# A change to a kernel

A Trainium2 kernel in raw Bass. Each change is traced through the code before it is run; then its result is given, and at the end why.

## The inputs

From the reference program:

~~~python
D_MODEL = 1024
BATCH = 1
SEQ = 256
DEPTH = 2
GRID_W = 64
CTX_LEN = 256
HEAD_DIM = 64
MIX_WIDTH = D_MODEL
N_MIX_HEADS = MIX_WIDTH // HEAD_DIM
N_DIR = 2
RET_HEADS = N_MIX_HEADS // 4
RET_WIDTH = RET_HEADS * HEAD_DIM
RET_CHUNK = 128
GDN_HEADS = N_MIX_HEADS // 4
GDN_WIDTH = GDN_HEADS * HEAD_DIM
GDN_CHUNK = 64
GDN_CONV = 5
SWA_HEADS = N_MIX_HEADS - RET_HEADS - GDN_HEADS
SWA_KV_HEADS = SWA_HEADS // 4
SWA_GROUP = SWA_HEADS // SWA_KV_HEADS
SWA_WIDTH = SWA_HEADS * HEAD_DIM
SWA_KV_WIDTH = SWA_KV_HEADS * HEAD_DIM
WINDOW = 128
ATTN_BLOCK = 128
ROPE_BASE = 10000.0
RET_COLS = 4 * RET_WIDTH
GDN_COLS = 4 * GDN_WIDTH + 2 * N_DIR * GDN_HEADS
SWA_COLS = SWA_WIDTH + 2 * SWA_KV_WIDTH
IN_COLS = RET_COLS + GDN_COLS + SWA_COLS
DENSE_FF = 2816
N_EXPERTS = 8
TOP_K = 2
EXPERT_FF = 3584
MOE_BLOCK = 128
N_DENSE_LAYERS = (DEPTH + 1) // 2
N_MOE_LAYERS = DEPTH // 2
EPS = 1e-6
kernel_name = 'hybrid_retention_deltanet_swa_moe_dit'
~~~

The reference program's inputs, by name, type and shape:

~~~text
x: float32 [1, 256, 1024]
c: float32 [1, 1024]
ctx: float32 [1, 256, 1024]
c_ctx: float32 [1024]
ada_w: float32 [2, 1024, 6144]
ada_b: float32 [2, 6144]
norm1_g: float32 [2, 1024]
w_in: float32 [2, 1024, 2832]
ret_decay: float32 [2, 2, 4]
ret_gn_g: float32 [2, 256]
gdn_conv_w: float32 [2, 5, 768]
gdn_a_log: float32 [2, 2, 4]
gdn_dt_bias: float32 [2, 2, 4]
gdn_norm_g: float32 [2, 64]
swa_sink: float32 [2, 8]
w_out: float32 [2, 1024, 1024]
norm2_g: float32 [2, 1024]
ffn_w1: float32 [1, 1024, 2816]
ffn_w3: float32 [1, 1024, 2816]
ffn_w2: float32 [1, 2816, 1024]
router_w: float32 [1, 1024, 8]
moe_w1: float32 [1, 8, 1024, 3584]
moe_w3: float32 [1, 8, 1024, 3584]
moe_w2: float32 [1, 8, 3584, 1024]
final_g: float32 [1024]
~~~

## The kernel

This version passes the check below. Parts that the changes do not touch are left out, as marked.

~~~python
from contextlib import ExitStack
import numpy as np
import concourse.bass as bass
from concourse import mybir
F32 = mybir.dt.float32
I32 = mybir.dt.int32
ALU = mybir.AluOpType
ACT = mybir.ActivationFunctionType
AX_X = mybir.AxisListType.X
P = 128
D = 1024
DT = D // P
CTX = 256
LAT = 256
TOK = CTX + LAT
# ... lines 16 to 58 left out
def const_table():
# ... lines 60 to 77 left out
    put("neg0", in_chunk(np.where(col >= row, 0.0, NEG)))
    put("neg1", in_chunk(np.where(col <= row, 0.0, NEG)))
# ... lines 80 to 84 left out
    kept = [(col // b == row // b) & np.where(row // b % 2 == 0, row >= col, row <= col) for b in LEVELS[1:]]
# ... lines 86 to 91 left out
    put("band", np.where(np.abs(i - j) <= 128, 0.0, NEG))
# ... lines 93 to 95 left out
    ang = np.where(f[:, None] < 16, (n // 64)[None, :], (n % 64)[None, :]).astype(np.float32) * inv[f % 16][:, None]
    put("cos", np.cos(ang))
    put("sin", np.sin(ang) * np.where(r % 64 < 32, -1.0, 1.0)[:, None])
# ... lines 99 to 110 left out
        self.sems, self.count, self.at = {}, {}, {}
# ... lines 112 to 115 left out
    def mark(self, name, key, n=1):
        self.count[name] = self.count.get(name, 0) + n
        assert (name, key) not in self.at, (name, key)
        self.at[name, key] = self.count[name]
        return self.sem(name), n
    def when(self, name, key):
        if self.known is None:
            return self.sem(name), 1
        return self.sem(name), self.known.at[name, key]
    def note(self, name, key, value):
        assert (name, key) not in self.at, (name, key)
        self.at[name, key] = value
    def noted(self, name, key, default):
        return self.at.get((name, key), default) if self.known is None else self.known.at[name, key]
def build(nc, A, out, ctab, known):
    ctx = ExitStack()
    with ctx:
        L = Ledger(nc, ctx, known)
        mark, when = L.mark, L.when
        def sb(name, n, dt=F32):
            return ctx.enter_context(nc.sbuf_tensor(name, [P, n], dt))
# ... lines 137 to 140 left out
        oT = hT
# ... lines 142 to 153 left out
        psum = [ctx.enter_context(nc.psum_tensor(f"bank{i}", [P, 512], F32)) for i in range(8)]
# ... lines 155 to 168 left out
        carve.at = SLOT
# ... lines 170 to 178 left out
        carve.at = 0
# ... lines 180 to 222 left out
        def smk(h, part):
            return grp(smask2 if h // 2 else arena, 2 * part + h % 2)
# ... lines 225 to 229 left out
        def so_key(l, m):
            return ("so", l, m // 2 if l else m)
# ... lines 232 to 247 left out
        def blocks(f):
            v = slot(where["up", f]).rearrange("p (h k w m n) -> p h k w m n", h=2, k=4, w=2, m=2)
# ... lines 250 to 254 left out
        def down_block(half, p):
            n = FF_PARTS[half][1] - FF_PARTS[half][0]
            v = slot(where["down", half, p])[:, 0:n * 2 * P].rearrange("p (k j i n) -> p k j i n", j=2, i=2, n=P)
# ... lines 258 to 345 left out
        where = {}
        def load(key, s, pieces):
            loads.append((key, s, pieces))
            where[key] = s
        def wtile(ap, c0, n):
            return ap[:, c0:c0 + n].rearrange("(k p) n -> p k n", p=P)
        def kslot(s, n=512):
            return slot(s)[:, 0:DT * n].rearrange("p (k n) -> p k n", k=DT)
        def first_ada(s):
            return slot(s).rearrange("p (k n) -> p k n", k=4)
        def load_ada(l, n, s):
            load(("ada", l, n), s, [(kslot(s), wtile(A["ada_w"][l], n * 512, 512))])
        for l in range(2):
# ... lines 359 to 364 left out
            for n, (name, c0) in enumerate((("gqk", 1024), ("gvz", 1536), ("kvab", None), ("sq", 2064),
                                            ("rqk", 0), ("rvg", 512))):
                at = (2, 1, 0, 2, 0, 0)[n] if l else n % 3
                v = kslot(at)
# ... lines 369 to 376 left out
            for n in range(2):
                load(("wo", l, n), n, [(kslot(n), wtile(A["w_out"][l], n * 512, 512))])
            if l == 0:
                s = 3
                for half, (f0, f1) in enumerate(FF_PARTS):
                    for f in range(f0, f1, 2):
                        v = kslot(s)
# ... lines 384 to 397 left out
        (moe_sel_ready, moe_gathered, moe_rows_ready, moe_spread, moe_spread_ready, moe_silu_ready,
         moe_hid_ready, moe_turned, moe_hidT_ready, moe_y_ready, moe_scattered, moe_added, ints_ready,
         out_stored, moe_picks, rows_stored, index_picked, index_summed, index_ready, rows_fetched1, rows_fetched2) = [
             ctx.enter_context(nc.semaphore(n)) for n in (
# ... lines 402 to 449 left out
        def both_halves(b, m):
            return psum[b][:, 0:m * 2 * P].rearrange("p (g a n) -> p g a n", a=2, n=P)
# ... lines 452 to 456 left out
        def open_bank(pe, key, b):
            if uses[b]:
                pe.wait_ge(L.sem(f"bank_read{b}"), uses[b])
            uses[b] += 1
            L.note("bank", key, b)
            L.note("turn", key, uses[b])
            return psum[b]
        def filled(key):
            return mark(f"bank_full{L.at['bank', key]}", key)
        def bank(key):
            return psum[L.noted("bank", key, 0)]
        def full(key):
            return when(f"bank_full{L.noted('bank', key, 0)}", key)
        def read(key):
            assert key not in was_read, key
            was_read.add(key)
            return L.sem(f"bank_read{L.noted('bank', key, 0)}"), 1
        def drained(key):
            return L.sem(f"bank_read{L.noted('bank', key, 0)}"), L.noted("turn", key, 1)
        def weights(key):
            return when(f"slot_full{where[key]}", key)
        def fill_frees(key, product):
            L.note("released", key, (f"bank_full{L.at['bank', product]}", product))
        def stepper(eng, name):
            sem = L.sem(name)
# ... lines 482 to 489 left out
        def _(sp):
# ... lines 491 to 495 left out
            for key, s, pieces in loads:
# ... lines 497 to 499 left out
                if s in held:
                    sp.wait_ge(*when(*L.noted("released", held[s], ("bank_full0", "-"))))
                if key in SUMS_LEAVE:
                    sp.wait_ge(*when(*L.noted("released", SUMS_LEAVE[key], ("bank_full0", "-"))))
# ... lines 504 to 510 left out
            def expert(u, e):
# ... lines 512 to 518 left out
                for n, (kind, c, b) in order:
                    s = moe_slot(u, n)
                    if first_item and n < HALVES:
# ... lines 522 to 526 left out
                        if s // 2 in held:
                            sp.wait_ge(*when(*L.noted("released", held[s // 2], ("bank_full0", "-"))))
# ... lines 529 to 565 left out
        def _(pe):
            rot = [0]
            ada_bank = [None]
            def product(key, banks=range(8)):
                banks = [b for b in banks if b != ada_bank[0]]
                rot[0] += 1
                return open_bank(pe, key, banks[rot[0] % len(banks)])
            def mm(o, w, x, start=True, stop=True):
                return nc.tensor.matmul(o, w, x, start=start, stop=stop)
# ... lines 575 to 581 left out
            def ada_first():
# ... lines 583 to 585 left out
                if i == 0:
                    open_bank(pe, key, 5)
                if i % 2 == 0:
                    pe.wait_ge(*weights(piece))
                for c in range(4):
                    ins = mm(psum[5][32 * c:32 * c + 32, :], condv[:, 4 * half + c, 6 - 2 * j:38 - 2 * j],
                             first_ada(where[piece])[:, c, i % 2 * 512:(i % 2 + 1) * 512], i == 0, i == 7)
# ... lines 593 to 595 left out
                elif i % 2:
                    ins.then_inc(*mark("ada_slot_used", piece))
                    L.note("released", piece, ("ada_slot_used", piece))
            def ada(count):
                for _ in range(count):
# ... lines 601 to 608 left out
                    if (j, half) == (0, 0):
                        open_bank(pe, key, 5)
                    if half == 0:
                        pe.wait_ge(*weights(("ada", l, n)))
                    for c in range(4):
                        k = 4 * half + c
                        ins = mm(psum[5][32 * c:32 * c + 32, :], condv[:, k, 6 - 2 * j:38 - 2 * j],
                                 kslot(where["ada", l, n])[:, k, :], (j, half) == (0, 0), (j, half) == (3, 1))
                    if half:
                        if j < 3:
                            ins.then_inc(*mark("ada_slot_used", (l, n)))
                            L.note("released", ("ada", l, n), ("ada_slot_used", (l, n)))
# ... lines 621 to 629 left out
            def raw_logits():
                pe.wait_ge(*when("router_scaled", 0))
                o = product("raw")
                for half in range(2):
                    for j in range(4):
                        k = 4 * half + j
                        pe.wait_ge(*drained(("wo", 1, k)))
# ... lines 637 to 662 left out
            def by_channel(key, w, c, x, lo=0, n=None, ks=range(DT), banks=range(8)):
                o = product(key, banks)
                for k in ks:
                    if n is not None:
                        pe.wait_ge(*when("mod", (n, k)))
                    ins = mm(o[:, lo:TOK], w[:, k, c * P:(c + 1) * P], x[:, k, lo:TOK], k == ks[0], k == ks[-1])
# ... lines 669 to 675 left out
            def late_half():
# ... lines 677 to 680 left out
                if half == 0:
                    pe.wait_ge(*weights(source))
                    open_bank(pe, key, (5, 7)[i % 2])
                o, w = psum[L.at["bank", key]], kslot(where[source])
# ... lines 685 to 693 left out
            def project(l):
                if l:
                    project_by_half()
                for name in ("kvab", "sq", "rqk", "rvg") if l else ("gqk", "gvz", "kvab", "sq", "rqk", "rvg"):
# ... lines 698 to 701 left out
                    pe.wait_ge(*weights((name, l)))
                    w = kslot(where[name, l])
# ... lines 704 to 728 left out
            def window(l):
# ... lines 730 to 751 left out
                def values(j):
                    m, t = pairs[j]
                    key = so_key(l, m)
                    if t == pairs[0][1] and not (l and m % 2):
                        open_bank(pe, key, 6 if l else 6 + m % 2)
                    o = psum[L.at["bank", key]]
# ... lines 758 to 797 left out
            def retention_scores(l, i, part):
                if (i, part) == (0, 0):
# ... lines 800 to 803 left out
                o = [product(("rs", l, 2 * i + p, part), range(6)) for p in range(2)]
                qs = slice(0, CTX) if part == 2 else slice(CTX, TOK)
                for j in range(2):
                    kt = j if part != 1 else 2 + j
                    for p in range(2):
                        hp = slice(p * HD, p * HD + HD)
                        ins = mm(o[p][:, j * 256:(j + 1) * 256], rqk[hp, 2 + i, kt * P:(kt + 1) * P], rqk[hp, i, qs])
                        if j:
                            ins.then_inc(*filled(("rs", l, 2 * i + p, part)))
            def retention(l):
                parts, lo = (2 if l else 3), needed(l)
                def values(i):
                    key = ("ro", l, i)
                    o = open_bank(pe, key, 6 + i)
                    for h in (2 * i, 2 * i + 1):
                        for part in range(parts):
                            pe.wait_ge(*drained(("rs", l, h, part)))
# ... lines 821 to 833 left out
                for part in range(parts):
                    if l == 0:
                        ada(1)
                    retention_scores(l, 1, part)
# ... lines 838 to 845 left out
                    mm(product(("rmean", l, i), range(6))[:, lo:TOK], const("centre"), oraw2[i][:, lo:TOK])\
                        .then_inc(*filled(("rmean", l, i)))
                if l == 0:
                    ada(2)
                head_scale("r", l, osq2, range(6))
            def head_scale(which, l, squared, banks):
                tiles = range(needed(l) // P, TT)
                o = product((which + "var", l), banks)
                for i in range(2):
                    pe.wait_ge(*when("head_square", (which, l, i)))
                    for t in tiles:
                        at = (2 * t + i) * 2
                        ins = mm(o[:, at:at + 2], squared[i][:, t * P:(t + 1) * P], const("head2"))
                ins.then_inc(*filled((which + "var", l)))
                if which == "g" and l == 0:
                    out_project_early(0)
                pe.wait_ge(*when("head_inverse", (which, l)))
                for i in range(2):
                    o = product((which + "scale", l, i), banks)
                    for t in tiles:
                        for q in range(2):
                            ins = mm(o[q * HD:(q + 1) * HD, t * P:(t + 1) * P],
                                     hroot[:, t, i, q:q + 1].to_broadcast([P, HD]), ident)
                    ins.then_inc(*filled((which + "scale", l, i)))
                if which == "g" and l == 0:
                    out_project_early(1)
            def delta_prepare(l):
                for c in range(6):
                    pe.wait_ge(*when("conv_silu", (l, c)))
                for t in range(TT):
                    for part, cs in enumerate((range(4), range(4, 6))):
                        key = ("ct", l, t, part)
                        o = product(key)
                        for j, c in enumerate(cs):
                            ins = turn(o[:, j * P:(j + 1) * P], acc2[:, c, t * P:(t + 1) * P])
# ... lines 881 to 886 stand in the diff
                    o = product(key)
                    for j in range(4):
                        ins = turn(o[:, j * P:(j + 1) * P], tok[:, t, j * P:(j + 1) * P])
                    ins.then_inc(*filled(key))
                if l == 0:
                    ada(1)
            def between(l, n, part):
# ... lines 894 to 916 stand in the diff
                RS = range(4) if l else range(5)
                def head(x, h):
                    return x[:, h * CHUNK:(h + 1) * CHUNK]
                for t, d in BOTH:
                    key = ("kq", l, d, t)
                    pe.wait_ge(*when(f"kbqd{d}", (l, t)))
                    o = product(key, R6)
                    for j in range(4):
                        ins = turn(o[:, j * P:(j + 1) * P], kbuf(d, t)[:, j * P:(j + 1) * P])
                    ins.then_inc(*filled(key))
                    key = ("dec", l, d, t)
                    o = product(key, R6)
                    for h in range(4):
                        at = 16 * d + 4 * t + h
                        for cs in CHUNKS:
                            ins = mm(o[cs, h * CHUNK:(h + 1) * CHUNK], gl[:, at:at + 1].to_broadcast([P, CHUNK]),
                                     const(f"incl{d}")[:, cs])
                    ins.then_inc(*filled(key))
                for t in range(TT):
                    if l == 0 and t:
                        ada(1)
                    for d in range(2):
                        pe.wait_ge(*drained(("kq", l, d, t)))
                    keys = [("kkqk", l, t, p) for p in range(2)]
                    o = [product(key, R6) for key in keys]
                    parts = 1 if l and t < 2 else 2
                    for a in range(parts):
                        for i in range(2):
                            for c in range(2):
                                ts = slice(t * P + c * CHUNK, t * P + (c + 1) * CHUNK)
                                for p in range(2):
                                    hp = slice(p * HD, p * HD + HD)
                                    if a:
                                        ins = mm(o[p][CHUNKS[c], 256 + i * CHUNK:256 + (i + 1) * CHUNK],
                                                 qkT[hp, 2 + i, ts], qkT[hp, i, ts])
                                    else:
                                        ins = mm(o[p][CHUNKS[c], 0:256].rearrange("p (d i n) -> p d i n", d=2, i=2)[:, :, i, :],
                                                 qkT[hp, 2 + i, ts], gBetas(t, i, c)[hp])
                                    if (a, i, c) == (parts - 1, 1, 1):
                                        ins.then_inc(*filled(keys[p]))
                if l == 0:
                    ada(1)
                def by_chunk(key, products):
                    o = product(key, R6)
                    for at, a, b in products:
                        for h in range(4):
                            for cs in CHUNKS:
                                ins = mm(o[cs, at + h * CHUNK:at + (h + 1) * CHUNK], head(a, h)[cs, :], b(h)[cs, :])
# ... lines 965 to 970 stand in the diff
                for v in range(1, 6):
                    for t in range(TT):
                        pe.wait_ge(*when("MT", (l, v, t)))
                        pe.wait_ge(*when("halves", (l, v, t)))
                        by_chunk(("P1", l, v, t), ((0, gMT(v, t), heads(gEF(t)[:, 0:256])),))
                    for t in range(TT):
                        pe.wait_ge(*drained(("P1", l, v, t)))
                        p1, ff = grp(gP1[0], t, 256), gEF(t)[:, 256:512]
                        by_chunk(("TB", l, v, t), ((0, ff, heads(p1)), (256, p1, heads(ff)))[v == 5:])
                for d in range(2):
                    w = [product(("w", l, d, c), R6) for c in range(2)]
                    for t in range(TT):
                        pe.wait_ge(*when("inverse", (l, t)))
                        pe.wait_ge(*when("rhs", (l, d, t)))
                        for i in range(2):
                            for c, cs in enumerate(CHUNKS):
                                for p in range(2):
                                    h = 2 * i + p
                                    at = t * P + i * CHUNK
                                    ins = mm(w[c][p * HD:p * HD + HD, at:at + CHUNK],
                                             grp(gRW[d], t, 256)[cs, h * HD:h * HD + HD], head(gTT(d, t), h)[cs, :])
                                    if (t, i, p) == (TT - 1, 1, 1):
                                        ins.then_inc(*filled(("w", l, d, c)))
                for j in range(4):
                    u = product(("u", l, j), R6)
                    for h in range(4):
                        hs = slice(h * HD, h * HD + HD)
                        for half in range(2):
                            for d in range(2):
                                t, c = steps(d)[2 * j + half]
                                cs = CHUNKS[c]
                                at = half * 256 + h * HD
                                ins = mm(u[cs, at:at + HD], head(gTT(d, t), h)[cs, :], grp(gRU[d], t, 256)[cs, hs])
# ... lines 1004 to 1007 left out
                for n in range(8):
# ... lines 1009 to 1027 left out
                    for d, (t, c) in enumerate(at_step):
                        if l and t < 2:
                            continue
                        if n % 2 == 0:
                            open_bank(pe, ("go", l, d, t), 6 + d)
                        elif d == 0:
                            pe.wait_ge(*when("from_vnew", (l, n - 1)))
                        for i in range(2):
                            at = i * P + c * CHUNK
                            for p in range(2):
                                hp = slice(p * HD, p * HD + HD)
                                ins = mm(psum[6 + d][hp, at:at + CHUNK], states[hp, d, i, :],
# ... lines 1040 to 1048 left out
                    for i in range(2):
                        for d, (t, c) in enumerate(at_step):
                            cs = CHUNKS[c]
                            for p in range(2):
                                hs = slice((2 * i + p) * HD, (2 * i + p + 1) * HD)
                                ins = mm(o[d][p * HD:p * HD + HD, i * HD:(i + 1) * HD], grp(gKD[d], t, 256)[cs, hs],
                                         vnew[cs, hs])
# ... lines 1056 to 1059 left out
                    for i in range(2):
                        for d, (t, c) in enumerate(at_step):
                            if l and t < 2:
                                continue
                            cs = CHUNKS[c]
                            at = i * P + c * CHUNK
                            for p in range(2):
                                h = 2 * i + p
                                ins = mm(psum[6 + d][p * HD:p * HD + HD, at:at + CHUNK],
                                         vnew[cs, h * HD:h * HD + HD], head(gAtt(d, t), h)[cs, :], False, i == 1)
# ... lines 1070 to 1077 left out
            def out_project_early(m):
                if m == 0:
                    for i in range(2):
                        pe.wait_ge(*when("ret_out", (0, i)))
                    for i in range(4):
                        pe.wait_ge(*drained(("so", 0, i)))
                    pe.wait_ge(*weights(("wo", 0, 0)))
                o = open_bank(pe, ("wo", 0, m), 6 + m)
                for k in (0, 1, 4, 5, 6, 7):
                    mm(o[:, :], kslot(where["wo", 0, 0])[:, k, m * P:(m + 1) * P], oT[:, k, :], k == 0, False)
            def out_project(l, lo):
                for i in range(2):
                    pe.wait_ge(*when("mixed", (l, i)))
                for n in range(2):
                    pe.wait_ge(*weights(("wo", l, n)))
                    for c in range(4):
                        m = 4 * n + c
                        if l == 0 and m < EARLY:
                            for k in (2, 3):
                                ins = mm(psum[L.at["bank", ("wo", 0, m)]][:, :], kslot(where["wo", 0, 0])[:, k, m * P:(m + 1) * P], oT[:, k, :], False, k == 3)
                            ins.then_inc(*filled(("wo", 0, m)))
                            continue
                        by_channel(("wo", l, 4 * n + c), kslot(where["wo", l, n]), c, oT, lo,
                                   ks=(2, 3) if l else range(DT))
                    fill_frees(("wo", l, n), ("wo", l, 4 * n + 3))
# ... lines 1103 to 1118 left out
            def out_project_by_half():
                pe.wait_ge(*weights(("wo", 0, 1)))
                w = kslot(where["wo", 0, 1])
                for name, cols in (("woc", slice(0, CTX)), ("wo", slice(CTX, TOK))):
                    for c in range(4):
                        key = (name, 0, 4 + c)
                        o = product(key)
                        for k in range(DT):
                            ins = mm(o[:, cols], w[:, k, c * P:(c + 1) * P], oT[:, k, cols], k == 0, k == DT - 1)
                        ins.then_inc(*filled(key))
                        if key == ("wo", 0, 4):
                            squares_sum(1, ("ss_ctx", 1), when("added_ctx", (1, DT - 1)), (0, 1))
                        if key == ("wo", 0, 5):
                            spread_root(("rstd_ctx", 1), when("root_ctx", 1), (0, 1))
                fill_frees(("wo", 0, 1), ("wo", 0, 7))
# ... lines 1134 to 1147 left out
            def project_by_half():
                pe.wait_ge(*weights(("gqk", 1)))
                w = [kslot(where[name, 1]) for name in ("gqk", "gvz")]
                def channel(c, cols, ks=range(DT)):
                    o = psum[L.at["bank", ("gc", 1, c)]]
                    for k in ks:
# ... lines 1154 to 1168 left out
                pe.wait_ge(*weights(("gvz", 1)))
# ... lines 1170 to 1178 left out
            def ffn():
                for half, (f0, f1) in enumerate(FF_PARTS):
                    for f in range(f0, f1, 2):
                        pe.wait_ge(*weights(("up", f)))
# ... lines 1183 to 1225 left out
                    for p in range(DT // 2):
                        pe.wait_ge(*weights(("down", half, p)))
# ... lines 1228 to 1233 left out
                        def down(name, a, x, ks=range(n)):
                            key = (name, (half, p))
                            if ks[0] == 0:
                                product(key)
                            o = psum[L.at["bank", key]]
                            for k in ks:
                                ins = mm(o[:, 0:CTX], a[:, k, :], x(k), k == 0, k == n - 1)
                            if ks[-1] == n - 1:
# ... lines 1242 to 1270 left out
            def full_here(key):
                return L.sem(f"bank_full{L.at['bank', key]}"), L.at[f"bank_full{L.at['bank', key]}", key]
# ... lines 1273 to 1329 left out
            for b in range(8):
                pe.wait_ge(L.sem(f"bank_read{b}"), uses[b])
# ... lines 1332 to 1334 left out
            def gather(u):
                n = GROUP * groups(u)
                for q in range(2):
                    for j in range(4):
                        for t in range(2):
                            ins = mm(psum[q][:, j * P:j * P + n],
# ... lines 1341 to 1343 left out
            def turn_fetched(u):
                n = GROUP * groups(u)
                pe.wait_ge((rows_fetched2, rows_fetched1)[u % 2], 16 * ((u + 1) // 2))
                for q in range(2):
                    for j in range(4):
                        ins = turn(psum[q][:, j * P:j * P + n],
                                   fetched(u)[0:n, (4 * q + j) * P:(4 * q + j + 1) * P], n)
                    ins.then_inc(moe_gathered, 1)
            def index_sums():
                pe.wait_ge(index_picked, 2 * (EXPERTS - 1))
                for col in range(1, EXPERTS):
                    for t in range(2):
                        ins = mm(psum[7][:, col - 1:col], index_pick(col, t), const("token")[:, t:t + 1], t == 0, t == 1)
                ins.then_inc(index_summed, 1)
            def scatter(u):
# ... lines 1359 to 1361 left out
                for g in range(G):
                    for half in range(2):
                        for j in range(4):
                            rows_of = slice(GROUP * j, GROUP * j + GROUP)
                            ins = mm(psum[4 + j][:, half * 256:(half + 1) * 256],
# ... lines 1367 to 1369 left out
            def item(u, deferred):
                G = groups(u)
                cs, at0 = chunks_of(u), chunks_before(u)
                first_item = type(u) is int and u == 0
                order = {k: n for n, k in enumerate(stream(cs))}
# ... lines 1375 to 1378 left out
                def up(kind, c):
                    bank0 = 0 if kind == "w1" else 2
                    n = width(c)
                    for b in parts(c):
                        nk = DT // len(parts(c))
                        w = piece(kind, c, b).rearrange("p (k n) -> p k n", k=nk)
                        for g in range(G):
                            o = psum[bank0 + g * n // 512]
# ... lines 1387 to 1394 left out
                def up_both(c, bs):
                    n = width(c)
                    for b in bs:
                        w = piece("w13", c, b).rearrange("p (k a n) -> p k a n", k=2, a=2)
                        for g in range(G):
                            at = g * 2 * n % 512
                            o = psum[g * 2 * n // 512][:, at:at + 2 * n].rearrange("p (a n) -> p a n", a=2)
# ... lines 1402 to 1408 left out
                def gate_up(i):
# ... lines 1410 to 1413 left out
                    up("w1", cs[i])
                def lin_up(i):
                    if i or not first_item:
                        pe.wait_ge(moe_hid_ready, at0 + i)
                    up("w3", cs[i])
                def turn_hidden(i):
# ... lines 1420 to 1424 left out
                    if i == len(cs) // 2:
                        pe.wait_ge(moe_spread_ready, u + 1)
                    for x in range(G * width(cs[i]) // P):
                        ins = turn(psum[4 + x // 4][:, x % 4 * P:(x % 4 + 1) * P], hid[:, x * P:(x + 1) * P])
                    ins.then_inc(moe_turned, 1)
                def down(i):
                    c = cs[i]
# ... lines 1432 to 1435 left out
                    for b in parts(c):
                        w = piece("w2", c, b).rearrange("p (q n) -> p q n", q=2)
                        for q in range(2):
                            j, x = divmod(2 * b + q, per)
                            for g in range(G):
                                at = (g * per + x) * P + j * GROUP
                                for s in range(4):
                                    ins = mm(psum[6 + g // 2][GROUP * s:GROUP * (s + 1), g % 2 * 256:(g % 2 + 1) * 256],
                                             mhT[:, at:at + GROUP], w[:, q, s * 256:(s + 1) * 256],
                                             (i, b, q) == (0, 0, 0) and g % 2 == 0,
                                             (i, b, q) == (len(cs) - 1, parts(c)[-1], 1) and (g % 2 == 1 or g == G - 1))
                        ins.then_inc(moe_used, 1)
                def turn_spread():
                    pe.wait_ge(moe_sel_ready, u + 2)
                    for x in range(2 * G):
                        g, t = divmod(x, 2)
                        ins = turn(psum[4 + x // 4][:, x % 4 * P:(x % 4 + 1) * P],
                                   wpick[:, (t * 4 + g) * P:(t * 4 + g + 1) * P])
                    ins.then_inc(moe_spread, 1)
                n, mid = len(cs), len(cs) // 2
# ... lines 1456 to 1461 left out
                for i in range(1, n):
# ... lines 1463 to 1466 left out
                    if joint(cs[i]):
                        pe.wait_ge(moe_silu_ready, at0 + i)
                        up_both(cs[i], (0, 1))
                        turn_hidden(i - 1)
                        up_both(cs[i], (2, 3))
# ... lines 1472 to 1497 left out
            for q in range(2):
                pe.wait_ge(*when("final_rows", q))
                for t in range(2):
                    key = ("out", t, q)
                    o = open_bank(pe, key, 2 * t + q)
# ... lines 1503 to 1506 left out
        def _(act):
# ... lines 1508 to 1553 left out
            def norm(n, lo=0):
# ... lines 1555 to 1557 left out
                for k in range(DT - 2 if n == 2 else 0, DT):
                    if n == 4:
                        act.wait_ge(*when("final_residual", k))
                    else:
                        act.wait_ge(*drained(("x", k) if n == 0 else ("wo", l, k)) if n != 2 else when("down_done", (1, k // 2)))
# ... lines 1563 to 1579 left out
            def norm_by_half():
# ... lines 1581 to 1585 left out
                def square_latents(k):
                    square(k, lat_cols, drained(("wo", 0, k)), "square_lat", (1, k))
# ... lines 1588 to 1591 left out
                for k in range(4):
                    square(k, slice(0, TOK), drained(("wo", 0, k)), "square", (1, k))
# ... lines 1594 to 1685 left out
            def window(l):
# ... lines 1687 to 1693 left out
                def out_tile(m):
                    key = so_key(l, m)
# ... lines 1696 to 1698 left out
                    if l:
                        fn(oT[:, 3 + m:5 + m, CTX:TOK], bank(key)[:, :].rearrange("p (c n) -> p c n", c=2), ACT.Copy)\
                            .then_inc(*read(key))
                    else:
                        fn(oT[:, 4 + m, :], bank(key)[:, :], ACT.Copy).then_inc(*read(key))
# ... lines 1704 to 1812 left out
            def delta_finish(l):
# ... lines 1814 to 1816 left out
                for i in range(2):
                    fn((tmpA, tmpB)[i][:, lo:TOK], oT[:, 2 + i, lo:TOK], ACT.Square)\
# ... lines 1819 to 1892 left out
            def rows_out(u):
                n = GROUP * groups(u)
                for q in range(2):
                    act.wait_ge(moe_gathered, u * 2 + (q + 1))
                    fn(hg[:, 4 * q:4 * q + 4, 0:n], psum[q][:, :].rearrange("p (k n) -> p k n", k=4)[:, :, 0:n],
                       ACT.Copy).then_inc(moe_rows_ready, 1)
            def item(u):
                G = groups(u)
                def two_banks(dst, b, n, f):
                    for at in range(0, n, 512):
                        ins = fn(dst[:, at:min(n, at + 512)], psum[b + at // 512][:, 0:min(n - at, 512)], f)
                    return ins
                cs, at0 = chunks_of(u), chunks_before(u)
                def silu(i):
                    act.wait_ge(moe_used, done_at(u, "w1", cs[i]))
                    if i or not (type(u) is int and u == 0):
                        act.wait_ge(moe_turned, at0 + i)
                    if joint(cs[i]):
# ... lines 1911 to 1916 left out
                    two_banks(hid, 0, G * width(cs[i]), ACT.Silu).then_inc(moe_silu_ready, 1)
                def turned(i):
                    act.wait_ge(moe_turned, at0 + (i + 1))
                    two_banks(mhT, 4, G * width(cs[i]), ACT.Copy).then_inc(moe_hidT_ready, 1)
# ... lines 1921 to 1923 left out
                n, mid = len(cs), len(cs) // 2
# ... lines 1925 to 1956 left out
        def _(dve):
# ... lines 1958 to 2159 left out
            def retention(l):
# ... lines 2161 to 2166 left out
                def masked(h, part):
                    key = ("rs", l, h, part)
                    dve.wait_ge(*full(key))
                    v.scalar_tensor_tensor(out=smk(h, part), in0=bank(key)[:, :], scalar=SCALE,
                                           in1=dec(h)[:, 0:512] if part == 0 else dec(h)[:, 512:1024],
# ... lines 2172 to 2184 left out
                for i in range(2):
                    for part in range(2 if l else 3):
                        masked(2 * i, part)
                        masked(2 * i + 1, part)
# ... lines 2189 to 2193 left out
                for i in range(2):
                    dve.wait_ge(*when("head_square", ("r", l, i)))
                    dve.wait_ge(*(when("late_gates", l) if l else drained(("rg", l, i))))
                    (v.scalar_tensor_tensor(
                        out=oT[:, i, cols], in0=bank(("rmean", l, i))[:, cols],
                        scalar=VEC[l][:, V_RETG + i:V_RETG + i + 1], in1=rgate[:, i, cols],
                        op0=ALU.mult, op1=ALU.mult)).then_inc(*read(("rmean", l, i)))
                head_inverse("r", l, 0, "ret_out")
            def head_inverse(which, l, base, name):
# ... lines 2203 to 2206 left out
                for i in range(2):
# ... lines 2208 to 2211 left out
                    o = oT[:, base + i, cols]
# ... lines 2213 to 2230 left out
                settle()
                for t in range(TT):
                    dve.wait_ge(*drained(("ct", l, t, 0)))
                    x = tok[:, t, 0:512].rearrange("p (h n) -> p h n", n=HD)
                    v.tensor_tensor(x, x, ssq[:, 8 * t:8 * t + 8].unsqueeze(2).broadcast_to([P, 8, HD]), ALU.mult)\
                        .then_inc(*mark("qk_unit", (l, t)))
            def scaled(dst, src, f, at):
                return v.tensor_tensor(dst.rearrange("p (h n) -> p h n", h=4), src.rearrange("p (h n) -> p h n", h=4),
                                       f[:, at:at + 4].unsqueeze(2).broadcast_to([P, 4, HD]), ALU.mult)
            def delta(l):
                def beta_keys(t):
                    at = 16 + 4 * t
                    if t >= 2:
                        dve.wait_ge(*full(("kq", l, 1, t - 2)))
                    dve.wait_ge(*when("qk_unit", (l, t)))
                    step(scaled(kbuf(1, t)[:, 0:256], tok[:, t, 256:512], beta, at))
                    scaled(kbuf(1, t)[:, 256:512], tok[:, t, 0:256], gex, at).then_inc(*mark("kbqd1", (l, t)))
                beta_keys(0)
                beta_keys(1)
                for t, d in BOTH:
                    key = ("dec", l, d, t)
                    at = 16 * d + 4 * t
                    dve.wait_ge(*full(key))
                    v.tensor_tensor(grp(gP1[d], t, 256).rearrange("p (h n) -> p h n", h=4),
# ... lines 2255 to 2260 stand in the diff
                    for d in range(2):
                        dve.wait_ge(*when("decay_ready", (l, d, t)))
                    parts = 1 if l and t < 2 else 2
                    for p in range(2):
                        key = ("kkqk", l, t, p)
                        dve.wait_ge(*full(key))
                        for d in range(2):
                            decays = grp(gP1[d], t, 256).rearrange("p (i q n) -> p i q n", i=2, q=2)[:, :, p, :]
                            products = bank(key)[:, 128:384] if d else bank(key)[:, 0:512]
                            ins = v.tensor_tensor(
                                grp(gAA[d], t).rearrange("p (a i q n) -> p a i q n", a=2, i=2, q=2)[:, 0:parts, :, p, :],
                                products.rearrange("p (a x) -> p a x", a=2)[:, 0:parts, 0:P]
                                .rearrange("p a (i n) -> p a i n", i=2),
                                decays.unsqueeze(1).broadcast_to([P, parts, 2, CHUNK]), ALU.mult)
                            if d == 0:
                                step(ins)
                        ins.then_inc(*read(key))
                    for p in range(2):
                        dve.wait_ge(*drained(("kkqk", l, t, p)))
                    v.tensor_tensor(gAT(0, t), gAT(0, t), gAT(1, t), ALU.add).then_inc(*mark("both_keys", (l, t)))
                for t in range(TT):
                    dve.wait_ge(*when("MT", (l, 0, t)))
                    v.tensor_tensor(gS(t)[:, 256:512].rearrange("p (h n) -> p h n", h=4),
                                    const("eye").unsqueeze(1).broadcast_to([P, 4, CHUNK]),
                                    gMT(0, t).rearrange("p (h n) -> p h n", h=4), ALU.subtract)\
                        .then_inc(*mark("ST_first", (l, t)))
                def halves(lv, t):
                    v.tensor_tensor(gEF(t).rearrange("p (x n) -> p x n", n=CHUNK), gS(t).rearrange("p (x n) -> p x n", n=CHUNK),
                                    const("keep", lv - 1).unsqueeze(1).broadcast_to([P, 8, CHUNK]), ALU.mult)\
                        .then_inc(*mark("halves", (l, lv, t)))
                for t in range(TT):
                    dve.wait_ge(*when("ST_first", (l, t)))
                    dve.wait_ge(*drained(("T0", l, t)))
                    halves(1, t)
                for lv in range(1, 6):
                    cols = slice(256 if lv == 5 else 0, 512)
                    for t in range(TT):
                        key = ("TB", l, lv, t)
                        dve.wait_ge(*full(key))
                        x = gS(t)[:, cols]
                        v.tensor_tensor(x, x, bank(key)[:, cols], ALU.subtract).then_inc(*read(key))
                        dve.wait_ge(*drained(key))
                        if lv < 5:
                            halves(lv + 1, t)
                            continue
                        v.tensor_tensor(gEF(t).rearrange("p (d h n) -> p d h n", d=2, h=4),
                                        gS(t)[:, 256:512].rearrange("p (h n) -> p h n", h=4).unsqueeze(1)
                                        .broadcast_to([P, 2, 4, CHUNK]),
# ... lines 2309 to 2314 stand in the diff
                for n in range(8):
                    at_step = [steps(d)[n] for d in range(2)]
                    dve.wait_ge(*drained(("u", l, n // 2)))
                    for p in range(2):
                        key = ("vn", l, n, p)
                        dve.wait_ge(*full(key))
                        v.tensor_tensor(by_parity[:, :, p, :], gU(n).rearrange("p (i q n) -> p i q n", i=2, q=2)[:, :, p, :],
                                        bank(key)[:, 0:P].rearrange("p (i n) -> p i n", i=2), ALU.subtract)\
                            .then_inc(*read(key))
                    for d in range(2):
                        dve.wait_ge(*(drained(("su", l, d, n - 1)) if n else when("state_zero", l)))
                    v.tensor_tensor(decayed, states, step_decay(n), ALU.mult).then_inc(*mark("state_decayed", (l, n)))
                    dve.wait_ge(*when("state_decayed", (l, n)))
                    for d in range(2):
                        key = ("su", l, d, n)
                        dve.wait_ge(*full(key))
                        v.tensor_tensor(states[:, d], decayed[:, d],
                                        bank(key)[:, 0:P].rearrange("p (i n) -> p i n", i=2), ALU.add)\
                            .then_inc(*read(key))
                    for d, (t, c) in enumerate(at_step):
                        if n % 2 == 0 or l and t < 2:
                            continue
                        key = ("go", l, d, t)
                        dve.wait_ge(*full(key))
                        o = oT[:, 2:4, t * P:(t + 1) * P]
                        b = bank(key)[:, 0:256].rearrange("p (i n) -> p i n", i=2)
                        if n in (1, 5):
                            v.tensor_copy(o, b).then_inc(*read(key))
# ... lines 2343 to 2350 stand in the diff
                for d in range(2):
                    for n in ((7,) if l else (3, 7)):
                        dve.wait_ge(*drained(("go", l, d, steps(d)[n][0])))
                v.tensor_copy(mx[:, 2:3], gcs[:, 0:1]).then_inc(*mark("delta_out", l))
                for i in range(2):
                    o = oT[:, 2 + i, lo:TOK]
                    dve.wait_ge(*when("head_square", ("g", l, i)))
                    dve.wait_ge(*(when("late_gates", l) if l else drained(("z", l, i))))
                    step(v.scalar_tensor_tensor(out=o, in0=o, scalar=VEC[l][:, V_GDNG:V_GDNG + 1], in1=zgate[:, i, lo:TOK],
                                                op0=ALU.mult, op1=ALU.mult))
                settle()
                head_inverse("g", l, 2, "mixed")
            def residual(l, key, k, gate, lo):
                dve.wait_ge(*full(key))
                for cols, s in halves(lo):
                    ins = v.scalar_tensor_tensor(out=xT[:, k, cols], in0=bank(key)[:, cols],
                                                 scalar=modv[l][:, gate + k, s:s + 1], in1=xT[:, k, cols],
                                                 op0=ALU.mult, op1=ALU.add)
                    if s:
                        step(ins)
                ins.then_inc(*read(key))
            def add_half(n, k, cols, name):
                first = 4 if n == 1 else 6
                dve.wait_ge(*when("square_" + name, (n, k)))
# ... lines 2375 to 2381 left out
            def norm_by_half():
                ctx_cols, lat_cols = slice(0, CTX), slice(CTX, TOK)
                for k in range(4):
                    residual(0, ("wo", 0, k), k, 16, 0)
# ... lines 2386 to 2394 left out
                residual_half(("wo", 0, 4), 4, lat_cols, 0)
# ... lines 2396 to 2398 left out
                residual_half(("wo", 0, 5), 5, lat_cols, 0)
# ... lines 2400 to 2406 left out
                for k in (6, 7):
                    residual_half(("wo", 0, k), k, lat_cols, 0)
# ... lines 2409 to 2434 left out
            def weight_sums(f):
                dve.wait_ge(*weights(("up", f)))
# ... lines 2437 to 2447 left out
            def down_sums(half, p):
                f1 = FF_PARTS[half][1]
                dve.wait_ge(*weights(("down", half, p)))
# ... lines 2451 to 2613 left out
            for l in range(2):
# ... lines 2615 to 2641 left out
                for k in range(DT):
                    dve.wait_ge(*drained(("woe", l, k)))
                    residual(l, ("wo", l, k), k, 16, CTX)
# ... lines 2645 to 2814 left out
            def add_rows(u):
# ... lines 2816 to 2818 left out
                for k in range(DT):
                    ins = v.scalar_tensor_tensor(out=xT[:, k, CTX:TOK], in0=psum[4 + k // 2][:, k % 2 * LAT:(k % 2 + 1) * LAT],
# ... lines 2821 to 2824 left out
            def item(u, deferred):
                G = groups(u)
                cs, at0 = chunks_of(u), chunks_before(u)
                def multiply(i):
                    dve.wait_ge(moe_used, done_at(u, "w3", cs[i]))
                    dve.wait_ge(moe_silu_ready, at0 + (i + 1))
                    if joint(cs[i]):
# ... lines 2832 to 2837 left out
                    n = G * width(cs[i])
                    for at in range(0, n, 512):
                        to = min(n, at + 512)
                        ins = v.tensor_tensor(hid[:, at:to], hid[:, at:to], psum[2 + at // 512][:, 0:to - at], ALU.mult)
# ... lines 2842 to 2845 left out
                if type(u) is int and u == 0:
                    dve.wait_ge(index_summed, 1)
                    v.tensor_copy(moe_index[:, :], psum[7][:, 0:EXPERTS - 1]).then_inc(index_ready, 1)
# ... lines 2849 to 2852 left out
                for i in range(1, len(cs)):
                    multiply(i)
                dve.wait_ge(moe_used, pieces_before(u) + len(stream(cs)))
                for at in range(0, G * 256, 512):
                    to = min(G * 256, at + 512)
                    ins = v.tensor_copy(yrow[:, at:to], psum[6 + at // 512][:, 0:to - at])
# ... lines 2859 to 2984 left out
        return L
# ... lines 2986 to 3005 left out
~~~

## The check

Each version is built for the chip and then run in the instruction-level simulator with its race detector on. The run must end, and the outputs must be finite and agree with the reference within bounds. A version can fail by a data race, a semaphore race, a deadlock, NaN or inf, wrong values, a read of memory that it has not written, or a refusal by the build. The simulator fills memory that was never written with NaN and refuses most reads of bytes that still belong to an earlier tile.

## Change 1, to the kernel above

~~~diff
--- before.py
+++ after.py
@@ -881,6 +881,8 @@
                         ins.then_inc(*filled(key))
                 if l == 0:
                     ada(2)
+                else:
+                    out_channels_early((0, 1))
                 for t in range(TT):
                     key = ("qkt", l, t)
                     pe.wait_ge(*when("qk_unit", (l, t)))
@@ -894,23 +896,32 @@
                 if l == 0:
                     ada(part)
                     return
-                ks = (0, 1, 4, 5, 6, 7)[3 * part:3 * part + 3]
+                c, odd = 4 + n // 2, n % 2
                 if (n, part) == (0, 0):
+                    pe.wait_ge(*weights(("wo", l, 1)))
+                if (odd, part) == (0, 0):
+                    product(("woe", l, c), (4, 5))
+                at = 3 * odd + 2 * part
+                ins = out_channel_part(c, UNMIXED[at:at + 2 - part])
+                if odd and part:
+                    ins.then_inc(*filled(("woe", l, c)))
+            UNMIXED = (0, 1, 4, 5, 6, 7)
+            def out_channel_part(c, ks):
+                w = kslot(where["wo", 1, c // 4])
+                for k in ks:
+                    ins = mm(psum[L.at["bank", ("woe", 1, c)]][:, CTX:TOK], w[:, k, (c % 4) * P:(c % 4 + 1) * P],
+                             oT[:, k, CTX:TOK], k == UNMIXED[0], k == UNMIXED[-1])
+                return ins
+            def out_channels_early(cs):
+                if cs[0] == 0:
                     for i in range(2):
-                        pe.wait_ge(*when("ret_out", (l, i)))
+                        pe.wait_ge(*when("ret_out", (1, i)))
                     for i in range(4):
-                        pe.wait_ge(*drained(so_key(l, i)))
-                key = ("woe", l, n)
-                if part == 0:
-                    if n % 4 == 0:
-                        pe.wait_ge(*weights(("wo", l, n // 4)))
-                    product(key, (4, 5))
-                w = kslot(where["wo", l, n // 4])
-                for k in ks:
-                    ins = mm(psum[L.at["bank", key]][:, CTX:TOK], w[:, k, (n % 4) * P:(n % 4 + 1) * P],
-                             oT[:, k, CTX:TOK], k == 0, k == 7)
-                if part:
-                    ins.then_inc(*filled(key))
+                        pe.wait_ge(*drained(so_key(1, i)))
+                    pe.wait_ge(*weights(("wo", 1, 0)))
+                for c in cs:
+                    open_bank(pe, ("woe", 1, c), 6 + c % 2)
+                    out_channel_part(c, UNMIXED).then_inc(*filled(("woe", 1, c)))
             CHUNKS = (slice(0, CHUNK), slice(CHUNK, P))
             def delta(l):
                 R6 = range(6)
@@ -965,6 +976,8 @@
                     ins.then_inc(*filled(key))
                 def heads(x):
                     return lambda h: head(x, h)
+                if l:
+                    out_channels_early((2, 3))
                 for t in range(TT):
                     pe.wait_ge(*when("ST_first", (l, t)))
                     by_chunk(("T0", l, t), ((0, gS(t)[:, 256:512], lambda h: const("eye")),))
@@ -2255,6 +2268,8 @@
                                     bank(key)[:, 0:256].rearrange("p (h n) -> p h n", h=4),
                                     gcs[:, at:at + 4].unsqueeze(2).broadcast_to([P, 4, CHUNK]), ALU.subtract)\
                         .then_inc(*read(key))
+                    if l and t < 2 and d == 0:
+                        residual(l, ("woe", l, t), t, 16, CTX)
                     if d and t < 2:
                         beta_keys(t + 2)
                 for t in range(TT):
@@ -2309,6 +2324,8 @@
                                         const("tri").rearrange("p (d n) -> p d n", d=2).unsqueeze(2)
                                         .broadcast_to([P, 2, 4, CHUNK]), ALU.mult).then_inc(*mark("inverse", (l, t)))
                 v.memset(tmpB[:, 0:256], 0.0).then_inc(*mark("state_zero", l))
+                for c in (2, 3) if l else ():
+                    residual(l, ("woe", l, c), c, 16, CTX)
                 if l == 0:
                     ada(1, 1)
                 by_parity = vnew.rearrange("p (i q n) -> p i q n", i=2, q=2)
@@ -2343,8 +2360,8 @@
                         else:
                             dve.wait_ge(*drained(("go", l, 1 - d, t)))
                             v.tensor_tensor(o, o, b, ALU.add).then_inc(*read(key))
-                    if l:
-                        residual(l, ("woe", l, n), n, 16, CTX)
+                    if l and n % 2:
+                        residual(l, ("woe", l, 4 + n // 2), 4 + n // 2, 16, CTX)
                 settle()
             def delta_finish(l):
                 lo = needed(l)
~~~

### Trace

1. The hunks in order.
   - `delta_prepare`: for l = 1, `out_channels_early((0, 1))` is added between the "ct" and "qkt" turns.
   - `between`: it now serves channels 4 to 7 over two steps each, in banks (4, 5). New helpers `UNMIXED`, `out_channel_part` and `out_channels_early` are added; the last opens banks 6 and 7.
   - PE `delta`: `out_channels_early((2, 3))` goes in before the T0 products.
   - DVE `delta`: `residual` of woe 0 and 1 goes in the BOTH loop, of woe 2 and 3 after `state_zero`, and of woe 4 to 7 at odd n.

2. Slices in `between`. With `at = 3 * odd + 2 * part` and length `2 - part`:
   - n=0: part 0 gives UNMIXED[0:2] = 0, 1 and part 1 gives [2:3] = 4.
   - n=1: part 0 gives [3:5] = 5, 6 and part 1 gives [5:6] = 7.

   Start falls on k = 0 and stop on k = 7. Channel c = 4 + n // 2: n=4 gives 6, n=7 gives 7. `filled` comes at odd n, part 1, once per channel. DVE reads `4 + n // 2` at n = 1, 3, 5, 7. Keys woe 0 to 7 are each noted, filled and read once. The counts agree.

3. Is an unfinished accumulation in banks 4 and 5 disturbed between steps? `RS = range(4) if l else range(5)` is the set beside it. The lines that use RS are left out, but the removed code also held a woe bank open between its two parts. The bank is not released by DVE until the product is filled, and any other opening waits for `uses[b]` reads. Nothing can write it in between through `open_bank`. The suspicion closes on `pe.wait_ge(L.sem(f"bank_read{b}"), uses[b])`.

4. Weights. `wo 1,0` is in slot 0 and `wo 1,1` in slot 1. Channels 0 to 3 take `where["wo", 1, 0]`, awaited by `pe.wait_ge(*weights(("wo", 1, 0)))` in the cs[0] == 0 call. Channels 4 to 7 take slot 1, awaited at (n, part) = (0, 0). The release of both stays with `fill_frees(("wo", l, n), ("wo", l, 4 * n + 3))` in `out_project`, later on PE. Correct.

5. Operands of the early product. It reads `oT[:, k, CTX:TOK]` for k = 0, 1, 4 to 7. The first two are covered by `ret_out (1, i)`. The other four are covered by `drained(so_key(1, i))`, an ACT increment made when oT is written. Channels 2 and 3 are left to `out_project`. The outer order of the stages on PE is left out; the printed helpers put retention's products ahead of this point only if it is called earlier, and that order is not shown.

6. Residual operands. `residual` updates xT with the layer-1 gate, and the final one waits `drained(("woe", l, k))`, which resolves to the noted bank and turn for banks 6 and 7 also. The VectorE page of the Trainium skill says its drain does not make a read after write safe on one engine; here the completion increment and that wait provide the order. Each xT channel gets one woe and one wo addition. Closed.

7. Channels 2 and 3 in banks 6 and 7. PE opens them after kkqk; bank 6 needs woe 0 read and bank 7 woe 1. DVE reads those in the BOTH loop, whose needs (`full(("dec", ...))`, woe full) are issued earlier on PE. DVE reads woe 2 and 3 after `inverse`, whose needs are T0, P1 and TB. PE opens "go" in 6 and 7 only at n = 0. No cycle in this part.

8. Channels 0 and 1 in banks 6 and 7, opened in `delta_prepare(1)`. What does PE open before DVE can read them? The next lines are the four "qkt" turns, with
   `o = product(key)`
   and `product` defaults to `banks=range(8)`. This set includes 6 and 7, unlike R6 used in `delta`.

9. When does DVE read woe 0? The only reader is `residual(l, ("woe", l, t), t, 16, CTX)`, after `dve.wait_ge(*full(("dec", l, 0, 0)))` in the same trip. PE issues `("dec", 1, 0, 0)` in `delta`, after all of `delta_prepare`. So if any qkt product lands on bank 6, PE waits in `open_bank` for the read of woe 0. DVE waits for dec (1,0,0), which sits behind that PE wait. Each waits for the other for ever. Bank 7 gives the same cycle through woe 1.

10. Do the qkt products land there? `rot[0]` advances by one per `product`, never for `open_bank`. Let r be its value on entry to `delta_prepare(1)`. The ct turns take r+1 to r+8 (4 tiles × 2 parts), and the qkt turns take r+9 to r+12. With eight banks these are (r+1) to (r+4) mod 8. They avoid 6 and 7 only if (r+1) mod 8 is 0, 1 or 2: three residues of eight. For example, r+1 = 3 gives 3, 4, 5, 6, and the last turn blocks on bank 6. If `ada_bank[0]` still excluded bank 5, the list would be 0, 1, 2, 3, 4, 6, 7, and four consecutive indices of seven avoid the last two only for two starts.

11. The value r depends on products in left-out lines of both layers, so it cannot be formed. Nothing printed aligns `rot[0]` before the qkt loop, and no line restricts qkt to six banks. The former code opened woe only in banks 4 and 5 inside `delta`, after all qkt turns, so the cycle is new.

12. Could the layer-1 ct turns meet a similar trap? They come before the new call, and their banks do not yet hold woe. The later kq, dec and kkqk products use R6 and never touch 6 or 7. Only the four qkt products are exposed.

13. Weighing. Slices, keys, weights and final ordering hold. The riskiest place is the pair of banks left full across four rotating openings over eight banks, while their reader stands behind a later PE product. Five rotations of eight end in a permanent wait; three pass. No printed line selects a safe rotation, so the forecast is a hang, with substantial doubt because the rotation count is hidden.

Verdict before the run: it deadlocks (chance of passing: 42 in 100).

### Result

The version deadlocked.

~~~text
DeadlockException: Deadlock detected!
simulate(): machine quiescent with 21 timeline(s) still parked — deadlock:
  core 0 I-186: parked on SemWait { wait: SyncWait { sync_type: semaphore, id: 151, ant_name: Some("bank_full4"), wait_mode: sem_ge_imm, wait_value: Some(98), wait_reg: None }, receive_overhead_ns: 0 }
  core 0 I-19004: parked on SemWait { wait: SyncWait { sync_type: semaphore, id: 149, ant_name: Some("bank_full6"), wait_mode: sem_ge_imm, wait_value: Some(51), wait_reg: None }, receive_overhead_ns: 8 }
  core 0 I-21995: parked on SemWait { wait: SyncWait { sync_type: semaphore, id: 148, ant_name: Some("bank_full2"), wait_mode: sem_ge_imm, wait_value: Some(89), wait_reg: None }, receive_overhead_ns: 7 }
  core 0 I-23313: parked on SemWait { wait: SyncWait { sync_type: semaphore, id: 153, ant_name: Some("bank_full1"), wait_mode: sem_ge_imm, wait_value: Some(89), wait_reg: None }, receive_overhead_ns: 35 }
[cut]
~~~

## Trying a fix

Steps 8 to 11 found it: `("qkt", 1, t)` rotates onto unread `woe` 0 or 1. The wait for `bank_full6` at 51 is likely the reader of that turn; the list is cut before PE's wait. The turns need banks 0 to 5, so the early products stay put.

~~~diff
--- before.py
+++ after.py
@@ -887,5 +887,5 @@
                     key = ("qkt", l, t)
                     pe.wait_ge(*when("qk_unit", (l, t)))
-                    o = product(key)
+                    o = product(key, range(6) if l else range(8))
                     for j in range(4):
                         ins = turn(o[:, j * P:(j + 1) * P], tok[:, t, j * P:(j + 1) * P])
~~~

With layer 1 limited to six banks, no qkt turn waits for `woe` 0 or 1, so PE reaches `dec` and DVE reads both. Later printed products stay within banks 0 to 5 while 6 and 7 are held, and `rot[0]` advances as before. The bank counts follow the ledger. The remaining risk is a second fault in the left-out stage order, or a race in the moved residuals; it weighs moderately. Chance of passing: 82 in 100.

The patched version passed the check.

The run confirms that keeping layer 1's qkt turns off banks 6 and 7 ends the deadlock; the patched version was not run on a chip. It does not settle which engine held the `bank_full6` wait, since that reading rests on left-out lines. The patch cures the fault and keeps all of the change. It gives up two banks for four turns. Another fix, which was not run, would move the `out_channels_early((0, 1))` call behind the qkt turns.

## Why change 1 failed

The rule comes from the code. `open_bank` waits on `bank_read` for all earlier uses of a bank, so reopening a full bank blocks PE until its reader comes, and that reader may not depend on a PE product that is issued after the reopening. Before change 1, woe used banks (4, 5) and was opened inside `delta`, after every qkt turn.

A chip would hang as well (not run): the semaphore waits are unsatisfiable, the first cause that the Trainium skill's page on debugging hangs lists.

The trace in hindsight. Steps 8 and 9 decided the case and hold. One statement in step 7 is false: it says that PE opens "go" in banks 6 and 7 only at n = 0. The code opens them at every even n (`if n % 2 == 0:`), apart from the tiles that layer 1 skips. None of these openings comes before the n loop, so that step's finding of no cycle there stands. The count in step 10 holds when recounted: three safe starts of eight, and two of seven if bank 5 is excluded. Step 11 rested on left-out products, so the rotation stayed open; the deadlock, and its cure by keeping the qkt turns alone off 6 and 7, settle that it was unsafe. Step 5 left the outer order of the PE stages open, and the pass of the patched version settles that for the simulator.

To carry over. When a change leaves a PSUM bank full across later products, list every bank opening PE makes before the last PE instruction that its reader waits for, directly or through another engine. Include fixed banks and the default ranges of rotating choices, and check that none picks that bank.
